# A change to a kernel

A Trainium2 kernel in Tile for eight cores. Each change is traced through the code before it is run; then its result is given, and at the end why.

## The inputs

From the reference program:

~~~python
D_MODEL = 2048
BATCH = 1
SEQ = 512
DEPTH = 1
GRID_W = 64
CTX_LEN = 256
N_MIXERS = 3
N_MOD = 6
EPS = 1e-6
NEG_INF = -1e30
D_FF = 5632
FFN_CONV = 3
CHUNK = 128
A_WIDTH = 2 * D_MODEL
A_GROUPS = 16
NA_HEADS = 16
NA_HEAD_DIM = D_MODEL // NA_HEADS
NA_KH_MAX = 8
NA_KW = 16
RNN_WIDTH = D_MODEL
RNN_HEADS = 16
RNN_HEAD_DIM = RNN_WIDTH // RNN_HEADS
RNN_CONV = 4
RG_C = 8.0
N_A_LAYERS = (DEPTH + N_MIXERS - 1) // N_MIXERS
N_B_LAYERS = (DEPTH + N_MIXERS - 2) // N_MIXERS
N_C_LAYERS = (DEPTH + N_MIXERS - 3) // N_MIXERS
kernel_name = 'hybrid_interleaved_diffusion_block'
_drawn_inputs = setup_float32
def setup_float32(seed: int = 0) -> dict:
    key = jax.random.key(0)
    ks = iter(jax.random.split(key, 32))
    def nrm(shape, scale):
        return jax.random.normal(next(ks), shape, jnp.float32) * scale
    D = D_MODEL
    nA, nB, nC = N_A_LAYERS, N_B_LAYERS, N_C_LAYERS
    a0 = jax.random.uniform(next(ks), (nC, 2, RNN_WIDTH), jnp.float32, 0.9, 0.999)
    s = a0 ** (1.0 / RG_C)
    c_lam = jnp.log(s) - jnp.log1p(-s)
    return {
        'x': nrm((BATCH, SEQ, D), 1.0),
        'c': nrm((BATCH, D), 1.0),
        'ctx': nrm((BATCH, CTX_LEN, D), 1.0),
        'c_ctx': nrm((D,), 1.0),
        'ada_w': nrm((DEPTH, D, N_MOD * D), D ** -0.5),
        'ada_b': nrm((DEPTH, N_MOD * D), 0.02),
        'norm_g': 1.0 + nrm((DEPTH, 2, D), 0.05),
        'ffn_w_up': nrm((DEPTH, D, 2 * D_FF), D ** -0.5),
        'ffn_conv_w': nrm((DEPTH, FFN_CONV, 2 * D_FF), FFN_CONV ** -0.5),
        'ffn_conv_b': nrm((DEPTH, 2 * D_FF), 0.02),
        'ffn_w_down': nrm((DEPTH, D_FF, D), D_FF ** -0.5),
        'a_w_in': nrm((nA, D, 2 * A_WIDTH), D ** -0.5),
        'a_g_v': 1.0 + nrm((nA, A_WIDTH), 0.05),
        'a_w_s': nrm((nA, A_GROUPS, CHUNK, CHUNK), CHUNK ** -0.5),
        'a_b_s': nrm((nA, A_GROUPS, CHUNK), 0.1),
        'a_w_out': nrm((nA, A_WIDTH, D), A_WIDTH ** -0.5),
        'b_w_qkv': nrm((nB, D, 3 * D), D ** -0.5),
        'b_rpb': nrm((nB, NA_HEADS, 2 * NA_KH_MAX - 1, 2 * NA_KW - 1), 0.2),
        'b_w_out': nrm((nB, D, D), D ** -0.5),
        'c_w_in': nrm((nC, D, 2 * RNN_WIDTH), D ** -0.5),
        'c_conv_w': nrm((nC, RNN_CONV, RNN_WIDTH), RNN_CONV ** -0.5),
        'c_conv_b': nrm((nC, RNN_WIDTH), 0.02),
        'c_w_gate': nrm((nC, 2, 2, RNN_HEADS, RNN_HEAD_DIM, RNN_HEAD_DIM), RNN_HEAD_DIM ** -0.5),
        'c_b_gate': nrm((nC, 2, 2, RNN_HEADS, RNN_HEAD_DIM), 0.1),
        'c_lam': c_lam,
        'c_w_out': nrm((nC, RNN_WIDTH, D), RNN_WIDTH ** -0.5),
        'final_g': 1.0 + nrm((D,), 0.05),
    }
def setup_float32(seed=0):
    import zlib
    import numpy as np
    out = dict(_drawn_inputs(seed))
    spreads = {}
    factors = {'ffn_conv_b': 5.166}
    for name, (base, spread) in spreads.items():
        noise = np.random.default_rng([zlib.crc32(name.encode()), seed]).standard_normal(out[name].shape)
        drawn = base * np.exp(spread * noise) if base else spread * noise
        out[name] = jnp.asarray(drawn.astype(out[name].dtype))
    for name, factor in factors.items():
        out[name] = (out[name] * factor).astype(out[name].dtype)
    return out
def setup_inputs():
    return {k: jnp.asarray(v).astype(jnp.bfloat16) for k, v in setup_float32(0).items()}
~~~

## The kernel

This version passes the check below.

~~~python
from concourse import mybir
import concourse.bass as bass
from concourse.masks import make_identity
BF = mybir.dt.bfloat16
F32 = mybir.dt.float32
AF = mybir.ActivationFunctionType
ALU = mybir.AluOpType
AX = mybir.AxisListType
ET = mybir.EngineType
C8 = ("core_a", "core_b", "hbm")
EPS = 1e-6
GROUP = [list(range(8))]
def input_shard_spec():
    return {
        "x": (None, None, C8),
        "norm_g": (None, None, C8),
        "ffn_w_down": (None, None, C8),
        "a_g_v": (None, C8),
        "a_w_s": (None, C8, None, None),
        "a_b_s": (None, C8, None),
        "a_w_out": (None, None, C8),
        "final_g": (C8,),
    }
def kernel(tc, ins, outs):
    nc = tc.nc
    order = {ET.PE, ET.SP, ET.Pool, ET.Activation, ET.DVE}
    with (
        tc.sbuf_pool(name="big", bufs=1) as big,
        tc.sbuf_pool(name="one", bufs=1) as one,
        tc.sbuf_pool(name="wk", bufs=2) as wk,
        tc.psum_pool(name="ps", bufs=6) as ps,
        tc.psum_pool(name="pm", bufs=2) as pm,
        tc.manual_schedule(engines=order),
    ):
        body(tc, nc, ins, outs, big, one, wk, ps, pm)
def body(tc, nc, ins, outs, big, one, wk, ps, pm):
    V, S, P, T = nc.vector, nc.scalar, nc.gpsimd, nc.tensor
    H0, U0, W0, O0, N0, T0 = 0, 50176, 95232, 129024, 145600, 161984
    n_all = big.tile([128, 8, 2, 512], BF, name="n_all", offset=H0)
    h_all = [
        [big.tile([128, 8, 2, 256], BF, name=f"h_all{h}{g}", offset=H0 + 16384 + 16384 * h + 8192 * g) for g in range(2)]
        for h in range(2)
    ]
    ada01 = big.tile([128, 16, 2, 256], BF, name="ada01", offset=U0)
    ada2 = big.tile([128, 16, 256], BF, name="ada2", offset=U0 + 16384)
    ada3 = big.tile([128, 16, 256], BF, name="ada3", offset=U0 + 24576)
    ada4 = big.tile([128, 16, 256], BF, name="ada4", offset=U0 + 32768)
    ada5 = big.tile([128, 16, 256], BF, name="ada5", offset=W0 + 25600)
    winv = big.tile([128, 16, 512], BF, name="winv", offset=W0)
    winu = big.tile([128, 16, 512], BF, name="winu", offset=W0 + 16384)
    wout = big.tile([128, 32, 256], BF, name="wout", offset=O0)
    n2_all = big.tile([128, 8, 2, 512], BF, name="n2_all", offset=N0)
    ident = one.tile([128, 128], BF, name="ident")
    make_identity(nc, ident[:])
    ones = one.tile([128, 128], BF, name="ones")
    V.memset(ones[:], 1.0)
    mhalf = one.tile([128, 4], F32, name="mhalf")
    V.memset(mhalf[:], -0.5)
    loads = []
    def after(i, j):
        tc.add_manual_dep(
            i.ins, j.ins.name,
            mybir.DependencyInfo(mybir.DependencyClass.Sync, mybir.DependencyReason.DATA),
            reason="pace loads",
        )
    def load(out, in_, depth=4):
        i = nc.sync.dma_start(out=out, in_=in_)
        if depth:
            if len(loads) >= depth:
                after(i, loads[-depth])
            loads.append(i)
        return i
    x_tok = one.tile([128, 4, 256], BF, name="x_tok")
    cT = one.tile([128, 16], BF, name="cT")
    rowsA = one.tile([9, 256], BF, name="rowsA")
    pid = nc.sync.partition_id()
    S.dma_start(out=x_tok[:], in_=ins["x"][0].rearrange("(t p) d -> p t d", p=128))
    warm = one.tile([128, 1], F32, name="warm")
    S.activation(out=warm[:], in_=ones[:, 0:1], func=AF.Tanh)
    S.dma_start(out=cT[:], in_=ins["c"][0].rearrange("(p j) -> p j", p=128))
    junk = big.tile([128, 256], BF, name="junk", offset=T0)
    junka = big.tile([128, 256], BF, name="junka", offset=T0 + 512)
    xs = one.tile([128, 4], F32, name="xs")
    for t in range(4):
        if t % 2:
            xsq = S.activation(out=junka[:], in_=x_tok[:, t], func=AF.Square, scale=2048.0**-0.5, accum_out=xs[:, t : t + 1])
        else:
            V.scalar_tensor_tensor(
                out=junk[:], in0=x_tok[:, t], scalar=1.0 / 2048.0, in1=x_tok[:, t],
                op0=ALU.mult, op1=ALU.mult, accum_out=xs[:, t : t + 1],
            )
    S.dma_start(out=rowsA[0:2, :], in_=ins["norm_g"][0])
    apid = nc.scalar.partition_id()
    S.dma_start(
        out=rowsA[2:8, :],
        in_=ins["ada_b"][0].rearrange("(m d) -> m d", m=6)[:, bass.ds(apid * 256, 256)],
    )
    ada = ins["ada_w"][0].rearrange("(p j) (m d) -> p j m d", p=128, m=6)
    for q in range(4):
        for m in range(2):
            i = load(
                ada01[:, 4 * q : 4 * q + 4, m, :], ada[:, 4 * q : 4 * q + 4, m, bass.ds(pid * 256, 256)],
                depth=4,
            )
            if q == 2 and m == 0:
                after(i, xsq)
    win = ins["a_w_in"][0].rearrange("(k p) c -> p k c", p=128)
    wv = []
    def load_winv(odd, q, depth):
        ks = slice(4 * q + odd, 4 * q + odd + 3, 2)
        wv.append(load(winv[:, ks, :], win[:, ks, bass.ds(pid * 512 + 4096, 512)], depth=depth))
    load_winv(0, 0, 4)
    load_winv(0, 1, 4)
    gate_b = {}
    def load_gate_bias(m):
        gate_b[m] = one.tile([128, 256], BF, name=f"gate_b{m}")
        load(
            gate_b[m][:],
            ins["ada_b"][0][bass.ds(pid * 256 + 2048 * m, 256)].unsqueeze(0).to_broadcast([128, 256]), depth=0,
        )
    load_gate_bias(2)
    ws_raw = one.tile([128, 2, 128], BF, name="ws_raw")
    load(ws_raw[:], ins["a_w_s"][0].rearrange("g p q -> p g q"), depth=0)
    gv_rows = one.tile([4, 128], BF, name="gv_rows")
    gv_load = load(gv_rows[:], ins["a_g_v"][0].rearrange("(j p) -> j p", p=128), depth=0)
    for odd, q, depth in ((0, 2, 1), (0, 3, 2), (1, 0, 2), (1, 1, 3), (1, 2, 3), (1, 3, 3)):
        load_winv(odd, q, depth)
    bs_bc = one.tile([128, 2, 128], BF, name="bs_bc")
    load(
        bs_bc[:],
        ins["a_b_s"][0].rearrange("g p -> (g p)").unsqueeze(0).to_broadcast([128, 256]).rearrange("c (g p) -> c g p", g=2),
        depth=0,
    )
    for q in range(8):
        load(winu[:, 2 * q : 2 * q + 2, :], win[:, 2 * q : 2 * q + 2, bass.ds(pid * 512, 512)])
    def load_ada(m, t, qs):
        for q in qs:
            load(t[:, 4 * q : 4 * q + 4, :], ada[:, 4 * q : 4 * q + 4, m, bass.ds(pid * 256, 256)])
    load_ada(2, ada2, range(4))
    load_ada(3, ada3, range(4))
    load_ada(4, ada4, range(2))
    wo = ins["a_w_out"][0].rearrange("(k p) d -> p k d", p=128)
    for q in range(8):
        load(wout[:, 4 * q : 4 * q + 4, :], wo[:, 4 * q : 4 * q + 4, :])
    load_ada(4, ada4, range(2, 4))
    tanh_c = one.tile([128, 16], F32, name="tanh_c")
    S.activation(out=tanh_c[:], in_=cT[:], func=AF.Tanh, scale=0.5)
    sc32 = one.tile([128, 16], F32, name="sc32")
    V.scalar_tensor_tensor(out=sc32[:], in0=tanh_c[:], scalar=1.0, in1=cT[:], op0=ALU.add, op1=ALU.mult)
    scf = one.tile([128, 16], F32, name="scf")
    V.tensor_scalar(out=scf[:], in0=sc32[:], scalar1=0.5, scalar2=None, op0=ALU.mult)
    sc = one.tile([128, 16], BF, name="sc")
    V.tensor_scalar(out=sc[:], in0=sc32[:], scalar1=0.5, scalar2=None, op0=ALU.mult)
    xs_all = one.tile([128, 8, 4], F32, name="xs_all")
    vs_all = [one.tile([128, 8, 2], F32, name=f"vs_all{h}") for h in range(2)]
    s2_all = [one.tile([128, 8, 1], F32, name=f"s2_all{t}") for t in range(4)]
    shared1 = [xs_all[:], n_all[:]] + [t[:] for t in vs_all]
    shared_b = [n2_all[:]] + [t[:] for p in h_all for t in p] + [t[:] for t in s2_all]
    def bcast(cc, sem, dst, src, pat, acq=None):
        n = cc.remote_dma_broadcast_einops(dst, src, remote_sem=sem, repeat=pat)
        cc.wait_inc(sem, n, acquire=[dst if acq is None else acq])
    def rstd(mean, width, name):
        r = one.tile([128, width], F32, name="r" + name)
        P.tensor_tensor(out=r[:], in0=mean, in1=mhalf[:, 0:width], op=ALU.pow)
        return r
    def mean_eps(parts, n):
        tot = wk.tile([128, 1], F32, name="tot", tag="tot")
        jr = wk.tile([128, n], F32, name="jr", tag=f"jr{n}")
        one_n = ones[:, 0:n]
        jr_o = jr[:]
        if len(parts.shape) == 3:
            one_n, jr_o = (a.rearrange("p (r k) -> p r k", r=8) for a in (one_n, jr_o))
        V.scalar_tensor_tensor(
            out=jr_o, in0=parts, scalar=EPS / n, in1=one_n, op0=ALU.add, op1=ALU.mult, accum_out=tot[:]
        )
        return tot
    def bigps(name):
        return ps.tile([128, 512], F32, name=name, tag="b")
    def smallps(name, dt=F32):
        return pm.tile([128, 512 if dt == F32 else 1024], dt, name=name, tag="m")
    with tc.collective(replica_groups=GROUP, shared_outs=shared1, sems=9) as cc:
        sem = iter(cc.sems)
        bcast(cc, next(sem), xs_all[:], xs[:], "R p f -> S p R f")
        xtot = one.tile([128, 4], F32, name="xtot")
        V.tensor_reduce(out=xtot[:], in_=xs_all[:].rearrange("p r t -> p t r"), axis=AX.X, op=ALU.add)
        V.tensor_scalar(out=xtot[:], in0=xtot[:], scalar1=EPS, scalar2=None, op0=ALU.add)
        rx = rstd(xtot[:], 4, "x")
        xn = big.tile([128, 4, 256], BF, name="xn", offset=T0 + 12288)
        for t in range(4):
            V.tensor_scalar(out=xn[:, t], in0=x_tok[:, t], scalar1=rx[:, t : t + 1], scalar2=None, op0=ALU.mult)
        mods = one.tile([128, 6, 2], F32, name="mods")
        def matvec(t, ms, js):
            for j in js:
                for m in ms:
                    T.matmul(
                        mp[t][:, 0:1] if m else mp_shift[:, t : t + 1],
                        lhsT=ada01[:, j, m, 128 * t : 128 * t + 128], rhs=sc[:, j : j + 1],
                        start=(j == 0 and (m == 1 or t == 0)), stop=(j == 15 and (m == 1 or t == 1)),
                    )
        def finish_mods(psum, m0, n):
            V.tensor_tensor(
                out=mods[:, m0 : m0 + n, :],
                in0=psum[:, 0 : 2 * n].rearrange("p (m t) -> p m t", t=2),
                in1=colA[:, :, 2 + m0 : 2 + m0 + n].rearrange("p t m -> p m t"),
                op=ALU.add,
            )
        mp_shift = smallps("mp_shift")
        mp = [bigps(f"mp{t}") for t in range(2)]
        for t in range(2):
            matvec(t, range(2), range(0, 8))
        colp = smallps("colp", BF)
        for t in range(2):
            T.transpose(colp[:, 8 * t : 8 * t + 8], rowsA[0:8, 128 * t : 128 * t + 128], ident[0:8, 0:8])
        colA = one.tile([128, 2, 8], F32, name="colA")
        V.tensor_copy(colA[:], colp[:, 0:16].rearrange("p (t v) -> p t v", t=2))
        g1b = one.tile([128, 2], F32, name="g1b")
        V.scalar_tensor_tensor(out=g1b[:], in0=colA[:, :, 3], scalar=1.0, in1=colA[:, :, 0], op0=ALU.add, op1=ALU.mult)
        for t in range(2):
            matvec(t, range(2), range(8, 12))
        xtp = []
        def x_transpose(d):
            tp = bigps(f"xtp{d}")
            tpb = tp[:].bitcast(BF)
            for t in range(4):
                T.transpose(tpb[:, 128 * t : 128 * t + 128], xn[:, t, 128 * d : 128 * d + 128], ident[:])
            xtp.append(tpb)
        x_transpose(0)
        vp = [bigps(f"vp{i}") for i in range(2)]
        def idle(n):
            x0 = x_tok[:, 0:2, :].rearrange("p t d -> p (t d)")
            T.matmul(vp[1][:, 0:n], lhsT=ones[:], rhs=x0[:, 0:n], start=True, stop=True)
        for t in range(2):
            matvec(t, [0], range(12, 16))
        idle(384)
        for t in range(2):
            matvec(t, [1], range(12, 16))
        x_transpose(1)
        for n in (512, 512, 512, 384):
            idle(n)
        vp += [bigps(f"vp{2 + i}") for i in range(2)]
        gs0 = one.tile([128, 2], F32, name="gs0")
        n_my = big.tile([128, 2, 512], BF, name="n_my", offset=T0 + 14336)
        def finish_scale(d):
            V.scalar_tensor_tensor(
                out=gs0[:, d : d + 1], in0=mp[d][:, 0:1], scalar=colA[:, d, 0:1], in1=g1b[:, d : d + 1],
                op0=ALU.mult, op1=ALU.add,
            )
        x_first = one.tile([128, 256], BF, name="x_first")
        V.tensor_copy(x_first[:], xtp[0][:, 0:256])
        V.tensor_tensor(out=mods[:, 0, :], in0=mp_shift[:, 0:2], in1=colA[:, :, 2], op=ALU.add)
        finish_scale(0)
        for t in range(4):
            hs = slice(128 * t, 128 * t + 128)
            V.tensor_scalar(out=n_my[:, 0, hs], in0=(x_first if t < 2 else xtp[0])[:, hs], scalar1=gs0[:, 0:1], scalar2=mods[:, 0, 0:1], op0=ALU.mult, op1=ALU.add)
            bcast(cc, next(sem), n_all[:, :, 0, hs], n_my[:, 0, hs], "R p f -> S p R f")
        finish_scale(1)
        for h in range(2):
            hs = slice(256 * h, 256 * h + 256)
            ni = S.activation(out=n_my[:, 1, hs], in_=xtp[1][:, hs], func=AF.Identity, scale=gs0[:, 1:2], bias=mods[:, 0, 1:2])
            after(ni, wv[4] if h else gv_load)
            bcast(cc, next(sem), n_all[:, :, 1, hs], n_my[:, 1, hs], "R p f -> S p R f")
        conv_rows = big.tile([4, 1408], BF, name="conv_rows", offset=T0 + 13312)
        cw, cb = ins["ffn_conv_w"][0], ins["ffn_conv_b"]
        for c0, src, n in ((0, (pid * 704), 704), (704, (pid * 704 + 5632) + 640, 64), (768, (pid * 704 + 5632), 640)):
            load(conv_rows[0:3, c0 : c0 + n], cw[:, bass.ds(src, n)], depth=0)
            load(conv_rows[3:4, c0 : c0 + n], cb[:, bass.ds(src, n)], depth=0)
        part = {}
        todo = []
        def queue_mod(m, src, n=16, merge=False):
            f = [one.tile([128, 256], F32, name=f"pf{i}", tag=f"pf{m % 2}{i}") for i in range(2)]
            o = [wk.tile([128, 256], BF, name=f"pb{m}{i}", tag=f"pb{i}") for i in range(2)]
            part[m] = o[0:1] if merge else o
            def step(j):
                i = j % 2
                dst = o[i] if j >= n - 2 and not merge else f[i]
                if j < 2:
                    V.tensor_scalar(out=dst[:], in0=src[:, j], scalar1=scf[:, j : j + 1], scalar2=None, op0=ALU.mult)
                else:
                    V.scalar_tensor_tensor(
                        out=dst[:], in0=src[:, j], scalar=scf[:, j : j + 1], in1=f[i][:], op0=ALU.mult, op1=ALU.add
                    )
                if merge and j == n - 1:
                    P.tensor_tensor(out=o[0][:], in0=f[0][:], in1=f[1][:], op=ALU.add)
            todo.extend([lambda j=j: step(j) for j in range(n)])
        def drain(n):
            for _ in range(min(n, len(todo))):
                todo.pop(0)()
        v_sb = big.tile([128, 4, 512], BF, name="v_sb", offset=T0)
        vss = [one.tile([128, 2], F32, name=f"vss{h}") for h in range(2)]
        junk5 = big.tile([128, 512], BF, name="junk5", offset=T0 + 12288)
        rv = []
        def v_mm(vp, t, kts):
            for kt in kts:
                T.matmul(
                    vp[:], lhsT=n_all[:, kt // 2, kt % 2, 128 * t : 128 * t + 128],
                    rhs=winv[:, kt, :], start=(kt == 0), stop=(kt == 15),
                )
        def v_out(h, vp, steps=0):
            for i in range(2):
                t = 2 * h + i
                S.activation(out=v_sb[:, t], in_=vp[i][:], func=AF.Gelu_apprx_tanh)
                V.scalar_tensor_tensor(
                    out=junk5[:], in0=v_sb[:, t], scalar=1.0 / 4096.0, in1=v_sb[:, t],
                    op0=ALU.mult, op1=ALU.mult, accum_out=vss[h][:, i : i + 1],
                )
                if i == 0:
                    drain(steps)
            bcast(cc, next(sem), vs_all[h][:], vss[h][:], "R p f -> S p R f")
        evens, odds = range(0, 16, 2), range(1, 16, 2)
        for n in (slice(0, 4), slice(4, 6), slice(6, 8)):
            for t in range(4):
                v_mm(vp[t], t, evens[n])
        for kt in odds:
            for t in range(2):
                v_mm(vp[t], t, [kt])
        v_out(0, vp[0:2])
        v_mm(vp[2], 2, odds)
        gvp = smallps("gvp", BF)
        T.transpose(gvp[:, 0:4], gv_rows[:], ident[0:4, 0:4])
        for g in range(2):
            T.transpose(gvp[:, 128 + 128 * g : 256 + 128 * g], ws_raw[:, g], ident[:])
        gvc = one.tile([128, 4], F32, name="gvc")
        V.tensor_copy(gvc[:], gvp[:, 0:4])
        wsT = one.tile([128, 2, 128], BF, name="wsT")
        V.tensor_copy(wsT[:], gvp[:, 128:384].rearrange("p (g q) -> p g q", g=2))
        v_mm(vp[3], 3, odds)
        def v_rstd(h, steps=0):
            vt = one.tile([128, 2], F32, name=f"vt{h}")
            V.tensor_reduce(out=vt[:], in_=vs_all[h][:].rearrange("p r t -> p t r"), axis=AX.X, op=ALU.add)
            V.tensor_scalar(out=vt[:], in0=vt[:], scalar1=EPS, scalar2=None, op0=ALU.add)
            r = rstd(vt[:], 2, f"v{h}")
            drain(steps)
            w = big.tile([128, 2, 2, 128], BF, name=f"wsr{h}", offset=T0 + 16384 + 1024 * h)
            for i in range(2):
                for g in range(2):
                    V.tensor_scalar(out=w[:, i, g], in0=wsT[:, g], scalar1=r[:, i : i + 1], scalar2=None, op0=ALU.mult)
            return w
        w0 = v_rstd(0)
        queue_mod(2, ada2, merge=True)
        v_out(1, vp[2:4], 4)
    with tc.collective(replica_groups=GROUP, shared_outs=shared_b, sems=12) as cc:
        sem = iter(cc.sems)
        u_sb = big.tile([128, 4, 512], BF, name="u_sb", offset=T0 + 4096)
        h_my = big.tile([128, 4, 512], BF, name="h_my", offset=T0 + 8192)
        def u_mm(h, jp):
            hs = slice(256 * h, 256 * h + 256)
            up = bigps(f"up{h}{jp}")
            for jj in range(2):
                j = 2 * jp + jj
                for kt in range(16):
                    T.matmul(
                        up[:, 256 * jj : 256 * jj + 256],
                        lhsT=winu[:, kt, 128 * j : 128 * j + 128],
                        rhs=n_all[:, kt // 2, kt % 2, hs], start=(kt == 0), stop=(kt == 15),
                    )
            S.activation(
                out=u_sb[:, 2 * jp : 2 * jp + 2, hs], in_=up[:].rearrange("p (j f) -> p j f", j=2),
                func=AF.Gelu_apprx_tanh,
            )
        def mix(h, g, w):
            mx = bigps(f"mx{h}{g}")
            st = wk.tile([128, 2, 256], BF, name="st", tag=f"st{g}")
            for jj in range(2):
                j = 2 * g + jj
                for i in range(2):
                    T.matmul(
                        mx[:, 256 * jj + 128 * i : 256 * jj + 128 * i + 128],
                        lhsT=v_sb[:, 2 * h + i, 128 * j : 128 * j + 128],
                        rhs=w[:, i, g], start=True, stop=True,
                    )
            for jj in range(2):
                j = 2 * g + jj
                V.scalar_tensor_tensor(
                    out=st[:, jj].rearrange("p (n q) -> p n q", n=2),
                    in0=mx[:, 256 * jj : 256 * jj + 256].rearrange("p (n q) -> p n q", n=2),
                    scalar=gvc[:, j : j + 1],
                    in1=bs_bc[:, g, :].unsqueeze(1).to_broadcast([128, 2, 128]),
                    op0=ALU.mult, op1=ALU.add,
                )
            return st
        def h_out(h, g, st):
            hs = slice(256 * h, 256 * h + 256)
            js = slice(2 * g, 2 * g + 2)
            V.tensor_tensor(out=h_my[:, js, hs], in0=st[:], in1=u_sb[:, js, hs], op=ALU.mult)
            if h + g < 2:
                h_send(h, g)
        def h_send(h, g):
            hs = slice(256 * h, 256 * h + 256)
            js = slice(2 * g, 2 * g + 2)
            bcast(cc, next(sem), h_all[h][g][:], h_my[:, js, hs], "R p j f -> S p R j f")
        def gate_row(m, dt):
            bp = smallps(f"gp{m}")
            T.matmul(bp[:, 0:256], lhsT=ones[:], rhs=part[m][0][:], start=True, stop=True)
            bc = one.tile([128, 256], dt, name=f"gate{m}")
            V.tensor_tensor(out=bc[:], in0=bp[:, 0:256], in1=gate_b[m][:], op=ALU.add)
            return bc
        for g in range(2):
            u_mm(0, g)
            if g == 0:
                drain(3)
                st = [mix(0, 0, w0)]
                h_out(0, 0, st[0])
                st.append(mix(0, 1, w0))
                w1 = v_rstd(1, 2)
                drain(4)
            else:
                h_out(0, 1, st[1])
                queue_mod(3, ada3)
                drain(8)
        st = [mix(1, g, w1) for g in range(2)]
        drain(9)
        u_mm(1, 0)
        h_out(1, 0, st[0])
        queue_mod(4, ada4, 14)
        drain(7)
        u_mm(1, 1)
        h_out(1, 1, st[1])
        gate2 = gate_row(2, F32)
        drain(1)
        wupA = big.tile([128, 16, 2, 320], BF, name="wupA", offset=U0)
        wupB = big.tile([128, 16, 2, 384], BF, name="wupB", offset=U0 + 20480)
        wdn = big.tile([128, 44, 256], BF, name="wdn", offset=W0)
        wup = ins["ffn_w_up"][0].rearrange("(k p) c -> p k c", p=128)
        gcol, vcol = pid * 704, pid * 704 + 5632
        def load_a(q, i):
            ks = slice(4 * q, 4 * q + 4)
            load(wupA[:, ks, i, :], wup[:, ks, bass.ds((gcol, vcol)[i] + 384, 320)], depth=3)
        load_a(0, 0)
        load_a(1, 0)
        x2 = one.tile([128, 4, 256], F32, name="x2")
        ss2 = one.tile([128, 4], F32, name="ss2")
        x2n = big.tile([128, 4, 256], BF, name="x2n", offset=T0)
        n2_my = big.tile([128, 2, 512], BF, name="n2_my", offset=T0 + 2048)
        yps = {}
        b_order = [(jp, r, jj) for rs in (range(6), (6,), (7,)) for jp in range(2) for r in rs for jj in range(2)]
        def b_mm(t, lo, hi):
            if t not in yps:
                yps[t] = bigps(f"yp{t}")
            for n in range(lo, hi):
                jp, r, jj = b_order[n] if t < 2 else (n // 16, (n // 2) % 8, n % 2)
                T.matmul(
                    yps[t][:, 0:256], lhsT=h_all[t // 2][jp][:, r, jj, 128 * (t % 2) : 128 * (t % 2) + 128],
                    rhs=wout[:, 4 * r + 2 * jp + jj, :], start=(n == 0), stop=(n == 31),
                )
        last_sq = [None]
        def b_sum(t):
            tmp = wk.tile([128, 256], F32, name="ytmp", tag="ytmp")
            V.tensor_tensor(out=tmp[:], in0=yps[t][:, 0:256], in1=gate2[:], op=ALU.mult)
            V.tensor_tensor(out=x2[:, t], in0=tmp[:], in1=x_tok[:, t], op=ALU.add)
            junkf = wk.tile([128, 256], F32, name="jf", tag="jf")
            last_sq[0] = S.activation(out=junkf[:], in_=x2[:, t], func=AF.Square, scale=2048.0**-0.5, accum_out=ss2[:, t : t + 1])
            bcast(cc, next(sem), s2_all[t][:], ss2[:, t : t + 1], "R p f -> S p R f")
        def load_behind(t, *pieces):
            for k, (q, i) in enumerate(pieces):
                load_a(q, i)
                if k == 0:
                    after(loads[-1], last_sq[0])
        def b_norm(t, steps=0):
            tot = mean_eps(s2_all[t][:, :, 0], 8)
            r2 = rstd(tot[:], 1, f"t{t}")
            drain(steps)
            V.tensor_scalar(out=x2n[:, t], in0=x2[:, t], scalar1=r2[:], scalar2=None, op0=ALU.mult)
        def b_transpose(t):
            ts = slice(128 * t, 128 * t + 128)
            tp = smallps(f"x2tp{t}", BF)
            for d in range(2):
                T.transpose(tp[:, 128 * d : 128 * d + 128], x2n[:, t, 128 * d : 128 * d + 128], ident[:])
            S.activation(out=n2_my[:, 0, ts], in_=tp[:, 0:128], func=AF.Identity, scale=gs2[:, 0:1], bias=mods[:, 3, 0:1])
            V.tensor_scalar(out=n2_my[:, 1, ts], in0=tp[:, 128:256], scalar1=gs2[:, 1:2], scalar2=mods[:, 3, 1:2], op0=ALU.mult, op1=ALU.add)
            bcast(cc, next(sem), n2_all[:, :, :, ts], n2_my[:, :, ts], "R p d f -> S p R d f")
        cwc = one.tile([128, 11, 4], F32, name="cwc")
        b_mm(0, 0, 32)
        b_sum(0)
        drain(len(todo) - 2)
        h_send(1, 1)
        load_behind(0, (2, 0))
        b_norm(0, 2)
        for t in range(1, 4):
            b_mm(t, 0 if t == 1 else 6, 32)
            b_sum(t)
            if t == 1:
                load_behind(1, (3, 0), (0, 1))
            if t == 2:
                load_behind(2, (1, 1), (2, 1), (3, 1))
                for q in range(4):
                    load(ada5[:, 4 * q : 4 * q + 4, :], ada[:, 4 * q : 4 * q + 4, 5, bass.ds(pid * 256, 256)], depth=2)
                for q in range(8):
                    ks = slice(2 * q, 2 * q + 2)
                    for i, c0 in enumerate((gcol, vcol)):
                        load(wupB[:, ks, i, :], wup[:, ks, bass.ds(c0, 384)], depth=2 if q < 2 else 4)
                load_gate_bias(5)
                fg_bc = one.tile([128, 256], BF, name="fg_bc")
                load(fg_bc[:], ins["final_g"][:].unsqueeze(0).to_broadcast([128, 256]), depth=0)
                wd = ins["ffn_w_down"][0].rearrange("(r c) d -> c r d", r=8)
                load(wdn[0:64, 0:4, :], wd[640:704].rearrange("c (m b) d -> b c m d", b=2)[0])
                load(wdn[64:128, 0:4, :], wd[640:704].rearrange("c (m b) d -> b c m d", b=2)[1])
                for i in (3, 4, 0, 1, 2):
                    for q in range(2):
                        load(wdn[:, 4 + 8 * i + 4 * q : 8 + 8 * i + 4 * q, :], wd[128 * i : 128 * i + 128, 4 * q : 4 * q + 4])
            if t < 3:
                b_mm(t + 1, 0, 6)
                if t == 1:
                    mp34 = smallps("mp34")
                    for k in range(4):
                        for i in range(2):
                            T.matmul(
                                mp34[:, k : k + 1], lhsT=part[3 + k // 2][i][:, 128 * (k % 2) : 128 * (k % 2) + 128],
                                rhs=ones[:, 0:1], start=(i == 0), stop=(i == 1 and k < 2),
                            )
                        for j in (14, 15) if k >= 2 else ():
                            T.matmul(
                                mp34[:, k : k + 1], lhsT=ada4[:, j, 128 * (k - 2) : 128 * (k - 2) + 128],
                                rhs=sc[:, j : j + 1], start=False, stop=(j == 15),
                            )
                    finish_mods(mp34, 3, 2)
                    gs2 = one.tile([128, 2], F32, name="gs2")
                    V.scalar_tensor_tensor(out=gs2[:], in0=mods[:, 4, :], scalar=1.0, in1=colA[:, :, 1], op0=ALU.add, op1=ALU.mult)
                b_transpose(t - 1)
                b_norm(t)
        cwp = smallps("cwp", BF)
        for i in range(11):
            T.transpose(cwp[:, 4 * i : 4 * i + 4], conv_rows[:, 128 * i : 128 * i + 128], ident[0:4, 0:4])
        V.tensor_copy(cwc[:], cwp[:, 0:44].rearrange("p (i v) -> p i v", v=4))
        def up_w(name, kt):
            if name == "mx":
                return wmx[:, kt, :]
            s_, i = int(name[0] == "v"), int(name[1])
            if i >= 3:
                return wupA[:, kt, s_, 128 * (i - 3) : 128 * (i - 3) + 128]
            return wupB[:, kt, s_, 128 * i : 128 * i + 128]
        par = {n: i for i, n in enumerate(["g0", "g1", "g2", "g3", "g4", "mx", "v0", "v1", "v2", "v3", "v4"])}
        zp = {}
        def up_mm(name, cs, kts=range(16)):
            if name not in zp:
                zp[name] = bigps("z" + name)
            for kt in kts:
                T.matmul(
                    zp[name][:, cs], lhsT=up_w(name, kt), rhs=n2_all[:, kt // 2, kt % 2, cs],
                    start=(kt == 0), stop=(kt == 15),
                )
        up_mm("g3", slice(0, 128))
        b_transpose(2)
        b_norm(3)
        up_mm("g3", slice(128, 256))
        up_mm("g4", slice(0, 256))
        b_transpose(3)
        wmx = big.tile([128, 16, 128], BF, name="wmx", offset=T0 + 14336)
        V.tensor_copy(wmx[:].rearrange("p k (s c) -> p k s c", s=2), wupA[:, :, :, 256:320])
        for nme in ("v3", "v4", "mx"):
            up_mm(nme, slice(0, 256))
        queue_mod(5, ada5, merge=True)
        drain(16)
    h2_all = [big.tile([128, 8, 512], BF, name=f"h2_all{i}", offset=H0 + 8192 * i) for i in range(5)]
    mix_all = big.tile([128, 9, 512], BF, name="mix_all", offset=H0 + 40960)
    fin_all = [big.tile([128, 8, 129], F32, name=f"fin_all{t}", offset=O0 + 4128 * t) for t in range(3)]
    fin_h = big.tile([128, 8, 131], F32, name="fin_h", offset=O0 + 12384)
    fin_l = big.tile([128, 131], F32, name="fin_l", offset=T0 + 16416)
    shared2 = [t[:] for t in h2_all] + [mix_all[:]] + [t[:] for t in fin_all] + [fin_h[:]]
    with tc.collective(replica_groups=GROUP, shared_outs=shared2, sems=12) as cc:
        sem = iter(cc.sems)
        groups = (slice(0, 128), slice(128, 208), slice(208, 256))
        split = groups[2].start
        cvn = [0]
        def conv(name):
            z, i = zp[name], par[name]
            k = cvn[0] % 4
            cvn[0] += 1
            t = big.tile([128, 512], F32, name="cv" + name, offset=T0 + 2048 * k)
            S.activation(out=t[:], in_=z[:], func=AF.Identity, scale=cwc[:, i, 1:2], bias=cwc[:, i, 3:4])
            V.scalar_tensor_tensor(out=t[:, 1:512], in0=z[:, 0:511], scalar=cwc[:, i, 0:1], in1=t[:, 1:512], op0=ALU.mult, op1=ALU.add)
            V.scalar_tensor_tensor(out=t[:, 0:511], in0=z[:, 1:512], scalar=cwc[:, i, 2:3], in1=t[:, 0:511], op0=ALU.mult, op1=ALU.add)
            return t
        def finish_mixed():
            t = conv("mx")
            sg = wk.tile([64, 512], BF, name="sgm", tag="sg")
            S.activation(out=sg[:], in_=t[0:64, :], func=AF.Silu)
            vm = wk.tile([64, 512], BF, name="vm", tag="st1")
            S.activation(out=vm[:], in_=t[64:128, :], func=AF.Copy)
            hm = big.tile([64, 512], BF, name="h2m", offset=T0 + 8192)
            V.tensor_tensor(out=hm[:], in0=sg[:], in1=vm[:], op=ALU.mult)
            both, n = next(sem), 0
            for dst in (mix_all[0:64, 1:9, :], mix_all[64:128, 0:8, :]):
                n += cc.remote_dma_broadcast_einops(dst, hm[:], remote_sem=both, repeat="R p f -> S p R f")
            cc.wait_inc(both, n, acquire=[mix_all[:]])
        def finish_g(i):
            t = conv(f"g{i}")
            sg = wk.tile([128, 512], BF, name=f"sg{i}", tag="sg")
            S.activation(out=sg[:], in_=t[:], func=AF.Silu)
            return sg
        def finish_v(i, sg):
            t = conv(f"v{i}")
            hm = big.tile([128, 512], BF, name=f"h2_{i}", offset=T0 + 9216 + 1024 * i)
            V.tensor_tensor(out=hm[:], in0=sg[:], in1=t[:], op=ALU.mult)
            bcast(cc, next(sem), h2_all[i][:], hm[:], "R p f -> S p R f")
        h1 = slice(256, 512)
        sgs = {}
        for i in (3, 4):
            up_mm(f"g{i}", h1)
            sgs[i] = finish_g(i)
            up_mm(f"v{i}", h1)
            finish_v(i, sgs[i])
        up_mm("mx", h1)
        finish_mixed()
        gate5 = gate_row(5, BF)
        x2hl = wk.tile([128, 2, 256 - split], BF, name="x2hl", tag="ytmp")
        S.copy(out=x2hl[:, 0], in_=x2[:, 3, split:256])
        V.tensor_tensor(out=x2hl[:, 1], in0=x2[:, 3, split:256], in1=x2hl[:, 0], op=ALU.subtract)
        def scale_wdn(lo, hi):
            V.tensor_tensor(
                out=wdn[:, lo:hi], in0=wdn[:, lo:hi],
                in1=gate5[:].unsqueeze(1).to_broadcast([128, hi - lo, 256]), op=ALU.mult,
            )
        chunks = [(28, 32), (32, 36), (36, 40), (40, 44), (0, 4), (4, 8), (8, 12), (12, 16), (16, 20), (20, 24), (24, 28)]
        for i in range(3):
            up_mm(f"g{i}", slice(0, 512))
            sgs[i] = finish_g(i)
            up_mm(f"v{i}", slice(0, 512))
            if i == 2:
                for ch in chunks[8:]:
                    scale_wdn(*ch)
            finish_v(i, sgs[i])
            if i < 2:
                for ch in chunks[4 * i : 4 * i + 4]:
                    scale_wdn(*ch)
        dps = {}
        def d_mm(t, pieces, cs=slice(0, 256)):
            key = (t, cs.start)
            if key not in dps:
                dps[key] = bigps(f"dp{t}_{cs.start}")
            o = dps[key][:, 0 : cs.stop - cs.start]
            ts = slice(128 * t, 128 * t + 128)
            if cs.start == split:
                for i in range(2):
                    T.matmul(o, lhsT=ident[:], rhs=x2hl[:, i], start=(i == 0), stop=False)
            for pc in pieces:
                for r in range(8 if pc >= 0 else 4):
                    if pc < 0:
                        l, k = mix_all[:, 2 * r + 1, ts], r
                    else:
                        l, k = h2_all[pc][:, r, ts], 4 + 8 * pc + r
                    T.matmul(o, lhsT=l, rhs=wdn[:, k, cs], start=(cs.start != split and pc == 3 and r == 0), stop=(pc == 2 and r == 7))
            return o
        fin_my = big.tile([128, 3, 129], F32, name="fin_my", offset=T0 + 14336)
        def d_out(o, msg, dst, x2t):
            x3 = wk.tile([128, 256], F32, name="x3", tag="st0")
            V.tensor_tensor(out=x3[:], in0=o, in1=x2t, op=ALU.add)
            jf = wk.tile([128, 256], F32, name="jf", tag="jf")
            S.activation(out=jf[:], in_=x3[:], func=AF.Square, scale=2048.0**-0.5, accum_out=msg[:, 128:129])
            V.tensor_tensor(out=msg[:, 0:128].bitcast(BF), in0=x3[:], in1=fg_bc[:], op=ALU.mult)
            bcast(cc, next(sem), dst, msg, "R p f -> S p R f")
        def d_out_group(k):
            cs = groups[k]
            o = d_mm(3, full, cs)
            n = cs.stop - cs.start
            if k < 2:
                x3 = wk.tile([128, n], F32, name="x3", tag="st0")
                V.tensor_tensor(out=x3[:], in0=o, in1=x2[:, 3, cs], op=ALU.add)
                o = x3[:]
            jf = wk.tile([128, n], F32, name="jf", tag="jf")
            S.activation(out=jf[:], in_=o, func=AF.Square, scale=2048.0**-0.5, accum_out=fin_l[:, 128 + k : 129 + k])
            ws = slice(cs.start // 2, cs.stop // 2)
            i = V.tensor_tensor(out=fin_l[:, ws].bitcast(BF), in0=o, in1=fg_bc[:, cs], op=ALU.mult)
            if k == 2:
                ws = slice(ws.start, 131)
            bcast(cc, next(sem), fin_h[:, :, ws], fin_l[:, ws], "R p f -> S p R f")
            return i
        def rstd_act(mean, name):
            r = one.tile([128, 1], F32, name="r" + name)
            S.activation(out=r[:], in_=mean, func=AF.Abs_reciprocal_sqrt)
            return r
        def store_last():
            tot = mean_eps(fin_h[:, :, 128:131], 24)
            r3 = rstd_act(tot[:], "f3")
            o = big.tile([128, 8, 256], BF, name="o3", offset=T0 + 4096)
            rows = outs[0][0, 384:512, :].rearrange("p (r d) -> p r d", r=8)
            src = fin_h[:, :, 0:128]
            for lo, hi, on_act in ((0, 2, False), (2, 7, False), (7, 8, True)):
                hs = slice(lo, hi)
                if on_act:
                    S.activation(out=o[:, hs], in_=src[:, hs].bitcast(BF), func=AF.Copy, scale=r3[:])
                else:
                    V.tensor_scalar(out=o[:, hs], in0=src[:, hs].bitcast(BF), scalar1=r3[:], scalar2=None, op0=ALU.mult)
                q = S if on_act else nc.sync
                q.dma_start(out=rows[:, hs], in_=o[:, hs])
        def scaled(t, on_act):
            f = fin_all[t]
            tot = mean_eps(f[:, :, 128], 8)
            r3 = rstd_act(tot[:], f"f{t}")
            o = big.tile([128, 8, 256], BF, name=f"o{t}", offset=T0 + 4096 * (t % 2))
            V.tensor_scalar(out=o[:, 0:4], in0=f[:, 0:4, 0:128].bitcast(BF), scalar1=r3[:], scalar2=None, op0=ALU.mult)
            if on_act:
                S.activation(out=o[:, 4:8], in_=f[:, 4:8, 0:128].bitcast(BF), func=AF.Copy, scale=r3[:])
            else:
                V.tensor_scalar(out=o[:, 4:8], in0=f[:, 4:8, 0:128].bitcast(BF), scalar1=r3[:], scalar2=None, op0=ALU.mult)
            return o
        def store(t, o, queue, behind=None):
            rows = outs[0][0, 128 * t : 128 * t + 128, :].rearrange("p (r d) -> p r d", r=8)
            for h, q in enumerate((nc.sync, queue)):
                i = q.dma_start(out=rows[:, 4 * h : 4 * h + 4], in_=o[:, 4 * h : 4 * h + 4])
                if behind is not None:
                    after(i, behind)
        early, full = [3, 4, -1, 0, 1], [3, 4, -1, 0, 1, 2]
        d_mm(0, early)
        d_mm(1, early)
        for t in range(2):
            d_out(d_mm(t, [2]), fin_my[:, t, :], fin_all[t][:], x2[:, t])
        for t in range(2):
            store(t, scaled(t, True), S)
        d_out(d_mm(2, full), fin_my[:, 2, :], fin_all[2][:], x2[:, 2])
        d_out_group(0)
        o2 = scaled(2, False)
        d_out_group(1)
        last = d_out_group(2)
        store(2, o2, nc.sync, last)
        store_last()
~~~

## The check

Each version is built for the chip and then run in the instruction-level simulator with its race detector on. The run must end, and the outputs must be finite and agree with the reference within bounds. A version can fail by a data race, a semaphore race, a deadlock, NaN or inf, wrong values, a read of memory that it has not written, or a refusal by the build. The simulator fills memory that was never written with NaN and refuses most reads of bytes that still belong to an earlier tile. Tile gives a tile its slot at its first write; tiles of one tag take their slots in the order in which the code first writes them, while other ready work may be reordered; a deadlock over slots is found when the kernel is built.

## Change 1, to the kernel above

~~~diff
--- before.py
+++ after.py
@@ -259,11 +259,11 @@
             ni = S.activation(out=n_my[:, 1, hs], in_=xtp[1][:, hs], func=AF.Identity, scale=gs0[:, 1:2], bias=mods[:, 0, 1:2])
             after(ni, wv[4] if h else gv_load)
             bcast(cc, next(sem), n_all[:, :, 1, hs], n_my[:, 1, hs], "R p f -> S p R f")
-        conv_rows = big.tile([4, 1408], BF, name="conv_rows", offset=T0 + 13312)
+        conv_rows = big.tile([8, 768], BF, name="conv_rows", offset=T0 + 14336 - 1536)
         cw, cb = ins["ffn_conv_w"][0], ins["ffn_conv_b"]
-        for c0, src, n in ((0, (pid * 704), 704), (704, (pid * 704 + 5632) + 640, 64), (768, (pid * 704 + 5632), 640)):
-            load(conv_rows[0:3, c0 : c0 + n], cw[:, bass.ds(src, n)], depth=0)
-            load(conv_rows[3:4, c0 : c0 + n], cb[:, bass.ds(src, n)], depth=0)
+        for r, c0, src, n in ((0, 0, (pid * 704), 704), (0, 704, (pid * 704 + 5632) + 640, 64), (4, 0, (pid * 704 + 5632), 640)):
+            load(conv_rows[r : r + 3, c0 : c0 + n], cw[:, bass.ds(src, n)], depth=0)
+            load(conv_rows[r + 3 : r + 4, c0 : c0 + n], cb[:, bass.ds(src, n)], depth=0)
         part = {}
         todo = []
         def queue_mod(m, src, n=16, merge=False):
@@ -405,7 +405,7 @@
                 drain(4)
             else:
                 h_out(0, 1, st[1])
-                queue_mod(3, ada3)
+                queue_mod(3, ada3, merge=True)
                 drain(8)
         st = [mix(1, g, w1) for g in range(2)]
         drain(9)
@@ -502,10 +502,11 @@
                 if t == 1:
                     mp34 = smallps("mp34")
                     for k in range(4):
-                        for i in range(2):
+                        parts = part[3 + k // 2]
+                        for i in range(len(parts)):
                             T.matmul(
-                                mp34[:, k : k + 1], lhsT=part[3 + k // 2][i][:, 128 * (k % 2) : 128 * (k % 2) + 128],
-                                rhs=ones[:, 0:1], start=(i == 0), stop=(i == 1 and k < 2),
+                                mp34[:, k : k + 1], lhsT=parts[i][:, 128 * (k % 2) : 128 * (k % 2) + 128],
+                                rhs=ones[:, 0:1], start=(i == 0), stop=(k < 2),
                             )
                         for j in (14, 15) if k >= 2 else ():
                             T.matmul(
@@ -518,8 +519,9 @@
                 b_transpose(t - 1)
                 b_norm(t)
         cwp = smallps("cwp", BF)
-        for i in range(11):
-            T.transpose(cwp[:, 4 * i : 4 * i + 4], conv_rows[:, 128 * i : 128 * i + 128], ident[0:4, 0:4])
+        for i in range(6):
+            n = 8 if i < 5 else 4
+            T.transpose(cwp[:, 8 * i : 8 * i + n], conv_rows[0:n, 128 * i : 128 * i + 128], ident[0:n, 0:n])
         V.tensor_copy(cwc[:], cwp[:, 0:44].rearrange("p (i v) -> p i v", v=4))
         def up_w(name, kt):
             if name == "mx":
@@ -528,7 +530,7 @@
             if i >= 3:
                 return wupA[:, kt, s_, 128 * (i - 3) : 128 * (i - 3) + 128]
             return wupB[:, kt, s_, 128 * i : 128 * i + 128]
-        par = {n: i for i, n in enumerate(["g0", "g1", "g2", "g3", "g4", "mx", "v0", "v1", "v2", "v3", "v4"])}
+        par = {"mx": 10} | {f"{n}{i}": 2 * i + k for i in range(5) for k, n in enumerate("gv")}
         zp = {}
         def up_mm(name, cs, kts=range(16)):
             if name not in zp:
@@ -674,7 +676,7 @@
             o = big.tile([128, 8, 256], BF, name="o3", offset=T0 + 4096)
             rows = outs[0][0, 384:512, :].rearrange("p (r d) -> p r d", r=8)
             src = fin_h[:, :, 0:128]
-            for lo, hi, on_act in ((0, 2, False), (2, 7, False), (7, 8, True)):
+            for lo, hi, on_act in ((0, 2, False), (2, 6, False), (6, 8, True)):
                 hs = slice(lo, hi)
                 if on_act:
                     S.activation(out=o[:, hs], in_=src[:, hs].bitcast(BF), func=AF.Copy, scale=r3[:])
~~~

### Trace

1. The hunks in order.
 - `conv_rows` goes from [4, 1408] at T0+13312 to [8, 768] at T0+14336-1536. The value-side rows move to partitions 4 to 7.
 - Its six loads take a row index `r`.
 - `queue_mod(3, ada3)` gains `merge=True`. This touches tags pb0, pb1, pf10, pf11 and a Pool add.
 - The `mp34` loop runs over `len(parts)`, with `stop=(k < 2)`.
 - The `cwp` transposes go from 11 of 4 rows to 5 of 8 rows and one of 4 rows.
 - `par` is renumbered for the columns of `cwc`.
 - `store_last` splits the blocks (0,2), (2,6), (6,8).

2. Contents of `conv_rows`. Rows 0:4 receive columns 0:704 from pid*704 (gate) and columns 704:768 from pid*704+5632+640 (the last 64 value columns). Rows 4:8 receive columns 0:640 from pid*704+5632. In each group the first three rows are `cw` and the fourth is `cb`. Columns 640:768 of rows 4:8 are never written. Are they read? Block i=5 uses `conv_rows[0:n, 640:768]` with n=4, so only rows 0:4 are read. This closes.

3. Transposes and `par`.
 - For i=0, `cwp[:, 0:8]` holds gate block 0 in columns 0:4 and value block 0 in 4:8. `cwc` index 0 is g0 and index 1 is v0.
 - For i=2, columns 16:24 give indices 4 and 5, which are g2 and v2.
 - For i=4, columns 32:40 give indices 8 and 9.
 - For i=5, columns 40:44 give index 10, the mixed block: gate channels 640:704 on partitions 0:64 and value channels 640:704 on 64:128.
 - `par` gives `2 * i + k`, with "mx" at 10, and `finish_mixed` uses `t[0:64]` as gate. All agree.
 - Each transpose writes an even count at an even start, so the paired two-byte writes of a PE transpose that the Trainium skill's PSUM page describes land in place. `ident[0:8, 0:8]` matches the eight input rows.

4. Where does `conv_rows` lie? A row is 768*2 = 1536 bytes, so the tile takes T0+12800 to T0+14336. The neighbours are:
 - `xn`, T0+12288, 4*256*2 = 2048 bytes, to T0+14336. Its last reads are in `x_transpose(1)`, earlier in the code.
 - `n_my`, T0+14336, 2048 bytes. It starts where the new tile ends, so the former overlap with it is gone.
 - `h_my`, T0+8192, 4096 bytes, to T0+12288. Disjoint.
 - `wmx`, from T0+14336. Disjoint.
 - `junk5`, `big.tile([128, 512], BF, ..., offset=T0 + 12288)`, 1024 bytes, to T0+13312.

 The old `conv_rows` began exactly at T0+13312, where `junk5` ends. The new one begins 512 bytes lower, so T0+12800 to T0+13312 belongs to both. On partitions 0 to 7 these are columns 0:256 of `conv_rows` and columns 256:512 of `junk5`.

5. Are the two lifetimes disjoint in the code? `conv_rows` is first written by its `load(...)` calls, before `part = {}`. `junk5` is first written in `v_out(0, vp[0:2])`, at `out=junk5[:]`, and last in `v_out(1, vp[2:4], 4)`. `conv_rows` is read only in the `cwp` loop of the second collective, after `b_norm(3 - 1)` of the t loop. The order is therefore load `conv_rows`, write `junk5` four times, read `conv_rows`. The lifetime of `junk5` sits inside that of `conv_rows`, on shared bytes.

6. What follows at the first write of `junk5`? A tile takes its place at its first write, and the release of the earlier tile depends on all its accessors. The release of `conv_rows` therefore needs the PE transposes in the `cwp` loop. The Vector instruction that writes `junk5` must wait for that release.

7. Can those transposes run while that Vector instruction waits? The PE stream is in code order under `tc.manual_schedule(engines=order)`. Before `cwp` it has `mix(0, 0, w0)`, whose `w0` comes from `v_rstd(0)`. That reads `vs_all[0]`, which is broadcast from `vss[0]`, written as `accum_out` of the very instruction that writes `junk5`. All later Vector work, such as the `gvc` copy and `b_sum`, also sits behind it on the in-order Vector queue. So `junk5` waits on `cwp`, and `cwp` waits on `junk5`. The cycle is closed on every schedule and every core.

8. Could the wait be absent, with offsets placed without a release wait? Then `junk5` would overwrite gate and value parameters for channels 0 to 255 with squared activations. The `cwp` read would meet another tile's bytes, and the convolutions for g0, g1, v0 and v1 would be wrong. No variant leaves `conv_rows` intact. The slot rule makes the cycle the first event.

9. `queue_mod(3, ..., merge=True)`. `part[3]` is `o[0:1]`. Steps 0 to 15 all write `f`, then Pool adds `f[0]` and `f[1]` into `o[0]`, both in SBUF. `o[1]` is never written, so it takes no slot. Tag pb0 with two slots serves m=2, 3, 4, 5. m=4 reuses the slot of m=2, whose reader is `gate_row(2, F32)`. The first steps of m=4 drained before that are steps 0 to 6 and write only `f`; steps 12 and 13, which write `o`, come later. Tags pf10 and pf11 are reused at m=5, well after the add. This closes.

10. `mp34`. For k=0 and 1 there is one part: one matmul with start and stop. For k=2 and 3, `part[4]` has two tiles: i=0 starts, i=1 has `stop=False`, then j=14, 15 accumulate and j=15 stops. The groups in the bank run one after another on different columns, so a later start clears only bits of finished columns. The merge rounds one sum to bf16 in place of two terms, a small change. `drain(len(todo) - 2)` and `b_norm(0, 2)` issue all steps before this read. This closes.

11. `store_last`. Blocks 0:2, 2:6 and 6:8 cover 0:8 once. Each store covers exactly what the preceding instruction of its branch wrote, and Scalar has the final two. This closes.

12. Weighing. The layout of the parameters, the merge, the PSUM groups and the stores all hold. The fault is the 512-byte overlap of `conv_rows` with `junk5`, whose writes fall between the loads and the reads of `conv_rows`. By the release rule this should be a circular wait, found at the build. Damaged parameters are the lesser alternative. The forecast is a deadlock.

Verdict before the run: it deadlocks (chance of passing: 3 in 100).

### Result

The version deadlocked.

~~~text
concourse.bass_interp.DeadlockException: Deadlock detected!
Tile wupA_708 (needed by I-711, InstDMACopy from kernel.py::67) is waiting for a slot of tag 'offset=50176 bytes=20480 bufs=1 align_bytes=32' of pool 'big' (bufs=1); live tiles on the bytes of that tag's free slots: ada2_117.
Tile junk5_365 (needed by I-415, InstTensorScalarPtr from kernel.py::302) is waiting for a slot of tag 'offset=174272 bytes=1024 bufs=1 align_bytes=32' of pool 'big' (bufs=1); live tiles on the bytes of that tag's free slots: conv_rows_355.
If tiles on the same bytes must be live at the same time, give one of them other bytes, for example with offset= or a larger ring window.
Core 0, ins I-417, InstTensorScalarPtr from kernel.py::302 deadlocked waiting for instruction I-415, InstTensorScalarPtr from kernel.py::302 to complete in instruction I-417
Core 0, ins I-418, InstRemoteDMABroadcastHostgenTriggerAnt from kernel.py::160 deadlocked waiting for instruction I-415, InstTensorScalarPtr from kernel.py::302 to complete in instruction I-418
Core 0, ins I-418, InstRemoteDMABroadcastHostgenTriggerAnt from kernel.py::160 deadlocked waiting for instruction I-417, InstTensorScalarPtr from kernel.py::302 to complete in instruction I-418
Core 0, ins I-419, InstRemoteWaitInc from kernel.py::161 deadlocked waiting for instruction I-418, InstRemoteDMABroadcastHostgenTriggerAnt from kernel.py::160 to complete in instruction I-419
Core 0, ins I-433, InstTensorCopy from kernel.py::323 deadlocked waiting for instruction I-417, InstTensorScalarPtr from kernel.py::302 to start in instruction I-433
Core 0, ins I-435, InstTensorCopy from kernel.py::325 deadlocked waiting for instruction I-433, InstTensorCopy from kernel.py::323 to start in instruction I-435
Core 0, ins I-445, InstTensorReduce from kernel.py::329 deadlocked waiting for instruction I-419, InstRemoteWaitInc from kernel.py::161 to complete in instruction I-445
[cut]
~~~

## Trying a fix

Steps 4 to 7 found it: junk5_365 (I-415) waits on conv_rows_355, and I-417, I-418 and I-419 follow from that. wupA_708 waits on ada2_117, whose Vector readers are queued behind. The repair needs scratch bytes free until v_out ends. Moving junk5 also keeps conv_rows clear of n_my.

~~~diff
--- before.py
+++ after.py
@@ -288,5 +288,5 @@
         v_sb = big.tile([128, 4, 512], BF, name="v_sb", offset=T0)
         vss = [one.tile([128, 2], F32, name=f"vss{h}") for h in range(2)]
-        junk5 = big.tile([128, 512], BF, name="junk5", offset=T0 + 12288)
+        junk5 = big.tile([128, 512], BF, name="junk5", offset=T0 + 11264)
         rv = []
         def v_mm(vp, t, kts):
~~~

The 1024 bytes of junk5 now end at T0+12288, below conv_rows. They meet only h_my, which Vector first writes in h_out(0, 0), after both v_out calls on its own queue, so no cycle arises. conv_rows still shares bytes with xn, whose last readers come earlier and need none of the new loads. The risk is a hidden fault in the transposes, the merge or the stores; recounting them shows none, so a pass is likely. Chance of passing: 90 in 100.

The patched version passed the check.

The pass confirms that the bytes shared with `conv_rows` were the fault, on the simulator but not on a chip. The patch cures it and gives up no part of the change. The forecast's "They meet only h_my" is false: `h2_2`, at T0+9216+1024*2, takes the same 1024 bytes, but its first write comes much later, in the third collective. Starting `conv_rows` at T0+13312 would also clear `junk5`, though it would meet `n_my` again.

## Why change 1 failed

The rule that decides the case comes from how Tile treats tiles placed by offset. Where they overlap, first writes keep program order, and each waits for the last use of the tiles written earlier on its bytes. Before the change, `conv_rows` began at T0+13312, exactly where `junk5` ended, so the scratch writes never waited for the `cwp` transposes.

On a chip. The build stops while the instructions are being ordered, so no program exists and nothing reaches a chip.

The trace in hindsight. Steps 4 to 7 decided it: the shared bytes, the nested lifetimes and the cycle through `w0`. The message confirms the pair `junk5` and `conv_rows`.

Step 9 is false in "steps 0 to 6". Before `drain(7)` two steps of m=3 are still queued, so it issues those two and steps 0 to 4 of m=4; `drain(1)` after `gate_row(2, F32)` issues step 5. Its closure stands, because steps 12 and 13 come later still. The neighbours in step 4 leave out `h2_3` and `h2_4`, at T0+12288 and T0+13312, which also lie on bytes of the new `conv_rows`. Both are first written in the third collective, after the `cwp` transposes, so they add no cycle.

Step 8's damaged parameters were not run. The patched version keeps the merge, the `cwp` and `mp34` groups and the store split. Its pass bears out steps 2, 3, 9, 10 and 11 in their closures for the simulator, with all these hunks together; no run tested one alone.

To carry over. When a tile with a fixed `offset=` is reshaped or moved, add up its byte range against every tile that shares its bytes. It waits for the last use of those first written earlier, and those first written later wait for its own last use. Look closest at a tile first written between its first write and its last read. A scratch tile such as `junk5` counts, because its writer may feed the very work that must run before the moved tile's last read.
